# A change to a kernel

A Trainium2 kernel in raw Bass. Each change is traced through the code before it is run; then its result is given, and at the end why.

## The inputs

From the reference program:

~~~python
D_MODEL = 1024
BATCH = 1
SEQ = 512
DEPTH = 1
CHUNK = 64
MEM_LEN = 256
MIX_DIM = D_MODEL
GLA_HEADS = 4
GLA_DV = MIX_DIM // 2 // GLA_HEADS
GLA_DK = GLA_DV // 2
GLA_GATE_RANK = 16
GLA_TAU = 16.0
SB_HEADS = 8
SB_HD = MIX_DIM // 2 // SB_HEADS
SB_BLOCK = 128
MEM_HEADS = 4
MEM_HD = D_MODEL // MEM_HEADS
N_EXPERTS = 32
TOP_K = 4
D_EXPERT = D_MODEL
SWIGLU_LIMIT = 7.0
SWIGLU_ALPHA = 1.702
EXPERT_BLOCK = 128
EPS = 1e-5
Q_G = GLA_HEADS * GLA_DK
V_G = GLA_HEADS * GLA_DV
SB_W = SB_HEADS * SB_HD
IN_SPLITS = (Q_G, Q_G, V_G, GLA_GATE_RANK, V_G, SB_W, SB_W, SB_W)
IN_DIM = sum(IN_SPLITS)
IN_OFFSETS = tuple(int(v) for v in np.cumsum(IN_SPLITS)[:-1])
kernel_name = "hybrid_gla_stickbreak_moe_block"
_drawn_inputs = setup_inputs
def setup_inputs(seed: int = 0) -> dict:
    key = jax.random.key(seed)
    ks = jax.random.split(key, 24)
    def nrm(k, shape, scale):
        return jax.random.normal(k, shape, jnp.float32) * scale
    def gain(k, shape):
        return 1.0 + 0.05 * jax.random.normal(k, shape, jnp.float32)
    L = DEPTH
    return {
        'x': nrm(ks[0], (BATCH, SEQ, D_MODEL), 1.0),
        'mem': nrm(ks[1], (BATCH, MEM_LEN, D_MODEL), 1.0),
        'g_mix': gain(ks[2], (L, D_MODEL)),
        'w_in': nrm(ks[3], (L, D_MODEL, IN_DIM), D_MODEL ** -0.5),
        'w_gla_gate': nrm(ks[4], (L, GLA_GATE_RANK, Q_G), GLA_GATE_RANK ** -0.5),
        'b_gla_gate': nrm(ks[5], (L, Q_G), 0.5),
        'g_gla_head': gain(ks[6], (L, GLA_DV)),
        'w_out': nrm(ks[7], (L, MIX_DIM, D_MODEL), MIX_DIM ** -0.5),
        'g_mem_q': gain(ks[8], (L, D_MODEL)),
        'g_mem_kv': gain(ks[9], (L, D_MODEL)),
        'w_mq': nrm(ks[10], (L, D_MODEL, MEM_HEADS * MEM_HD), D_MODEL ** -0.5),
        'w_mk': nrm(ks[11], (L, D_MODEL, MEM_HEADS * MEM_HD), D_MODEL ** -0.5),
        'w_mv': nrm(ks[12], (L, D_MODEL, MEM_HEADS * MEM_HD), D_MODEL ** -0.5),
        'w_mo': nrm(ks[13], (L, MEM_HEADS * MEM_HD, D_MODEL), (MEM_HEADS * MEM_HD) ** -0.5),
        'g_ffn': gain(ks[14], (L, D_MODEL)),
        'w_router': nrm(ks[15], (L, D_MODEL, N_EXPERTS), D_MODEL ** -0.5),
        'b_router': nrm(ks[16], (L, N_EXPERTS), 0.01),
        'w_gu': nrm(ks[17], (L, N_EXPERTS, D_MODEL, 2 * D_EXPERT), D_MODEL ** -0.5),
        'b_gu': nrm(ks[18], (L, N_EXPERTS, 2 * D_EXPERT), 0.02),
        'w_down': nrm(ks[19], (L, N_EXPERTS, D_EXPERT, D_MODEL), D_EXPERT ** -0.5),
        'b_down': nrm(ks[20], (L, N_EXPERTS, D_MODEL), 0.02),
        'g_final': gain(ks[21], (D_MODEL,)),
    }
def setup_inputs(seed=0):
    import zlib
    import numpy as np
    out = dict(_drawn_inputs(seed))
    spreads = {}
    factors = {'b_gu': 5.846, 'b_down': 6.682}
    for name, (base, spread) in spreads.items():
        noise = np.random.default_rng([zlib.crc32(name.encode()), seed]).standard_normal(out[name].shape)
        drawn = base * np.exp(spread * noise) if base else spread * noise
        out[name] = __import__('jax').numpy.asarray(drawn.astype(out[name].dtype))
    for name, factor in factors.items():
        out[name] = (out[name] * factor).astype(out[name].dtype)
    return out
~~~

## The kernel

This version passes the check below. Parts that the changes do not touch are left out, as marked.

~~~python
from contextlib import ExitStack
import numpy as np
import concourse.bass as bass
from concourse import mybir
F32 = mybir.dt.float32
F32R = mybir.dt.float32r
I32 = mybir.dt.int32
U32 = mybir.dt.uint32
ALU = mybir.AluOpType
ACT = mybir.ActivationFunctionType
AX = mybir.AxisListType
P = 128
T = 512
TT = T // P
D = 1024
KT = D // P
M = 256
MT_ = M // P
# ... lines 19 to 23 left out
MEM_HEADS = 4
E = 32
# ... lines 26 to 36 left out
        self.names, self.bank, self.taker, self.before = [], {}, {}, {}
        self.last, self.next = {}, 0
    def add(self, name, taker, pool=tuple(range(8))):
        b = pool[self.next % len(pool)]
        self.next += 1
        self.before[name] = self.last.get(b)
        self.last[b] = name
        self.names.append(name)
        self.bank[name], self.taker[name] = b, taker
# ... lines 46 to 50 left out
FILL = [
# ... lines 52 to 55 left out
    [("U", 0), ("U", 1), ("rg", 1)], [("U", 2), ("U", 3), ("rg", 2)],
    [("rg", 3)], [("O", 0, 0), ("O", 0, 1)],
    [("O", 1, 0), ("O", 1, 1)], [],
    [], [],
]
DVE_FILL = {"kg", "gz", "U", "rg", "O"}
def plan_banks():
    plan = Banks()
    plan.add(("gcols",), "dve")
    for k in range(KT):
        plan.add(("hT", k), "act" if k % 2 else "dve")
    for j in range(4):
        plan.add(("qs", j), "act" if j % 2 else "dve")
    for j in range(4):
        plan.add(("ks", j), "act" if j % 2 else "dve")
    plan.add(("bgu",), "act")
    for i in range(TT):
        plan.add(("vs", i), "act" if i % 2 else "dve", pool=(6, 7))
    for h in range(SB_HEADS):
# ... lines 75 to 96 stand in the diff
        for hp in range(2):
            plan.add(("sc", i, hp), "act")
    for h in range(MEM_HEADS):
        for mt in range(MT_):
# ... lines 101 to 107 stand in the diff
    for k in range(KT):
        plan.add(("h3T", k), "act" if k % 2 else "dve")
    plan.add(("logitsT",), "dve")
    plan.add(("logits",), "dve")
    plan.add(("ranks",), "dve")
    plan.add(("gatesT",), "dve")
    for i in range(TT):
        for half in range(2):
            plan.add(("bd", i, half), "dve")
    return plan
SB_SEG = [(0, 0, 0), (1, 0, 512), (2, 0, 896), (2, 256, 1152)]
SB_COLS = 1280
def build(nc, x, mem, g_mix, w_in, w_gla_gate, b_gla_gate, g_gla_head, w_out, g_mem_q, g_mem_kv,
          w_mq, w_mk, w_mv, w_mo, g_ffn, w_router, b_router, w_gu, b_gu, w_down, b_down, g_final, out):
    plan = plan_banks()
    rows_dram = nc.dram_tensor("rows_scratch", [T, D], F32).ap()
    acc_dram = nc.dram_tensor("acc_scratch", [T + PADS, D], F32).ap()
    table_dram = nc.dram_tensor("table_scratch", [C * COLS, 2], F32).ap()
    with ExitStack() as ctx:
        def sb(name, shape, dt=F32):
            return ctx.enter_context(nc.sbuf_tensor(name, shape, dt))
        def sem(name):
            return ctx.enter_context(nc.semaphore(name))
# ... lines 131 to 143 stand in the diff
        q_at = nc.sbuf_base
        QGb = sb("QGb", [P, 1024])
# ... lines 146 to 150 left out
        before = sb("before", [P, P])
# ... lines 152 to 156 left out
        gcols = sb("gcols", [P, 4 * KT + 1])
# ... lines 158 to 164 left out
        bgu_rows = MIX[0:E, 0:4, :].rearrange("p a b -> p (a b)")
# ... lines 166 to 176 left out
        vg = VGb[:, :].rearrange("p (i c) -> p i c", i=TT)
        og = VGb[:, :].rearrange("p (i h d) -> p i h d", i=TT, h=4)
        rg = RGb[:, :].rearrange("p (i c) -> p i c", i=TT)
        qg = QGb[:, :].rearrange("p (j t) -> p j t", j=2)
        state = STb[:, :].rearrange("p (c j d) -> p c j d", c=N_CHUNKS, j=2)
# ... lines 182 to 188 stand in the diff
        probs = scratch[:, 0:4096].rearrange("p (i h m) -> p i h m", i=TT, h=MEM_HEADS)
        probsT = scratch[:, 4096:8192].rearrange("p (h m t) -> p h m t", h=MEM_HEADS, m=MT_)
        neg_max = QGb[:, 0:16]
        row_sum = QGb[:, 16:32]
        w_rt = QGb[:, 32:32 + KT * E].rearrange("p (k e) -> p k e", k=KT)
        b_rt = QGb[0:E, 288:289]
        logitsT = STb[0:E, 0:T]
# ... lines 196 to 237 left out
        x_rows = H[0:C, 0:2, :].rearrange("p a b -> p (a b)")
        y_rows = H[0:C, 2:4, :].rearrange("p a b -> p (a b)")
        g_fin = H[:, 4:6, :].rearrange("p a b -> p (a b)")
        fl = MIX[:, :, :].rearrange("p a b -> p (a b)")
        xsT = fl[:, 0:768].rearrange("p (k c) -> p k c", k=KT)
        act_f = fl[:, 768:1152].rearrange("p (k c) -> p k c", k=4)
# ... lines 244 to 249 stand in the diff
        act_lo = nc.alloc_sbuf_tensor_at("act_lo", [P, KT, C], F32R, offset=q_at)
        psum = ctx.enter_context(nc.psum_tensor("psum", [P, 8, 512], F32))
        def bank(name):
            return psum[:, plan.bank[name], :]
# ... lines 254 to 258 left out
        s_mem = sem("mem_rows_loaded")
        s_route_w = sem("router_weights_loaded")
# ... lines 261 to 266 stand in the diff
        s_act = sem("act_step")
        s_dve = sem("dve_step")
# ... lines 269 to 331 left out
        def wait_filled(eng, name):
            eng.wait_ge(s_full, plan.filled(name))
        def wait_emptied(eng, name):
            eng.wait_ge(s_act_took if plan.taker[name] == "act" else s_dve_took, plan.emptied(name))
        def cols(w, a, n=512):
            return w[0, :, a:a + n].rearrange("(k p) c -> p k c", p=P)
        def slot(s):
            return ring[:, s, :].rearrange("p (k c) -> p k c", k=KT)
        LOADS = [
            (0, cols(w_in, QS), None), (1, cols(w_in, KS), None), (2, cols(w_in, VS), None),
# ... lines 342 to 355 stand in the diff
        def chunk_source(e, what):
            if what == "gate0":
# ... lines 358 to 366 left out
        def chunk_place(s, what):
            if what.startswith("down"):
                return ring[:, s, :].rearrange("p (k c) -> p k c", k=4)
            return slot(s)
        block = ctx.enter_context(nc.Block())
        @block.sync
        def _(sp):
            for i in range(TT):
                sp.dma_start(X[:, i, :], x[0, i * P:(i + 1) * P, :]).then_inc(s_x[i], 16)
            for s, src, after in LOADS:
                if after is not None:
                    wait_filled(sp, after)
                sp.dma_start(slot(s), src).then_inc(s_w[s], 16)
            for s, what in ITEM:
                wait_filled(sp, SLOT_FREED[s])
# ... lines 382 to 394 left out
            for i in range(TT):
                sp.dma_start(X[:, i, :], acc_dram[i * P:(i + 1) * P, :]).then_inc(s_x[i], 16)
# ... lines 397 to 401 left out
        def _(pe):
            mm = nc.tensor.matmul
            def begin(name):
                b = plan.before[name]
                if b is not None:
                    wait_emptied(pe, b)
                return bank(name)
            def done(last):
                last.then_inc(s_full, 1)
            def contract(dst, lhs, rhs):
# ... lines 412 to 417 stand in the diff
            done(nc.tensor.transpose(b[:, 0:33], gain_rows, ident[0:33, 0:33]))
            def transpose_rows(stage, src, count):
                for k in range(KT):
                    b = begin((stage, k))
                    for i in range(TT):
                        if k == 0:
                            pe.wait_ge(s_xn, count + i + 1)
                        last = nc.tensor.transpose(b[:, i * P:(i + 1) * P],
                                                   src[:, i, k * P:(k + 1) * P], ident[:, :])
                    done(last)
# ... lines 428 to 430 left out
            for j in range(4):
                wait_slot(pe, 0, 1)
                b = begin(("qs", j))
                done(contract(b, lambda k: slot(0)[:, k, j * P:(j + 1) * P], lambda k: H[:, k, :]))
# ... lines 435 to 448 left out
            def fill(g):
# ... lines 450 to 495 left out
                elif kind == "U":
                    pe.wait_ge(s_kd, 1)
                    wait_emptied(pe, ("vg", 3))
# ... lines 499 to 551 left out
            for name in (("qs", 2), ("qs", 3), ("ks", 2), ("ks", 3), ("vs", 2), ("vs", 3)):
# ... lines 553 to 567 left out
            for f in range(4):
                b = begin(("gT", f))
# ... lines 570 to 588 stand in the diff
                for u in range(2):
                    for mi in range(MT_):
                        k = 2 * kk + u
# ... lines 592 to 621 stand in the diff
                for hp in range(2):
                    b = begin(("sc", i, hp))
                    for u in range(2):
                        h = 2 * hp + u
                        for dt in range(2):
                            last = mm(b[:, u * 256:(u + 1) * 256], lhsT=qmT[:, 2 * h + dt, i * P:(i + 1) * P],
                                      rhs=kmT[:, 2 * h + dt, :], start=dt == 0, stop=dt == 1)
                    done(last)
            pe.wait_ge(s_prob, TT)
            for h in range(MEM_HEADS):
                for mt in range(MT_):
                    b = begin(("pT", h, mt))
# ... lines 634 to 636 left out
                    done(last)
            for name in (("vm", 1, 0), ("vm", 1, 1)):
                wait_emptied(pe, name)
            for h in range(MEM_HEADS):
                for mt in range(MT_):
                    wait_emptied(pe, ("pT", h, mt))
                for dt in range(2):
                    b = begin(("oc", h, dt))
                    for mt in range(MT_):
                        o = h * 256 + dt * P
# ... lines 647 to 655 stand in the diff
            pe.wait_ge(s_route_w, 32)
            b = begin(("logitsT",))
            done(contract(b[0:E, :], lambda k: w_rt[:, k, :], lambda k: H[:, k, :]))
            wait_emptied(pe, ("logitsT",))
            b = begin(("logits",))
# ... lines 661 to 663 left out
            done(last)
            pe.wait_ge(s_picks, 1)
            b = begin(("ranks",))
            for i in range(TT):
                for i2 in range(i + 1):
                    mm(b[:, i * E:(i + 1) * E], lhsT=(before if i2 == i else ones)[:, :],
                       rhs=picks[:, i2, :], start=i2 == 0, stop=i2 == i)
            for i in range(TT):
                last = mm(b[:, TT * E:(TT + 1) * E], lhsT=ones[:, :], rhs=picks[:, i, :], start=i == 0,
# ... lines 673 to 729 left out
        def _(act):
# ... lines 731 to 737 left out
            act.dma_start(w_glr[:, :, :], cols(w_in, GLR, 16)).then_inc(s_small, 16)
# ... lines 739 to 741 left out
            def took(name, ins):
                assert plan.taker[name] == "act"
                ch_took[0] += 1
                assert plan.emptied(name) == ch_took[0], name
                ins.then_inc(s_act_took, 1)
# ... lines 747 to 750 left out
            def norm_rows(base, col):
                for i in range(TT):
                    base(i)
                    ch.link(go(xn[:, i, :], X[:, i, :], ACT.Square, accum_out=ssq[:, col + i:col + i + 1]))
                    ch.link(power_half(rstd[:, col + i:col + i + 1], ssq[:, col + i:col + i + 1], D))
                    go(xn[:, i, :], X[:, i, :], ACT.Copy,
                       scale=rstd[:, col + i:col + i + 1]).then_inc(s_xn, 1)
# ... lines 758 to 761 left out
            def scaled_by_gain(name, dst, gain, k):
                wait_filled(act, name)
                took(name, go(dst, bank(name), ACT.Copy, scale=gcols[:, gain * KT + k:gain * KT + k + 1]))
            wait_emptied(act, ("gcols",))
# ... lines 766 to 770 left out
            for j in (1, 3):
                wait_filled(act, ("ks", j))
# ... lines 773 to 778 left out
            def fill(g):
# ... lines 780 to 801 left out
                elif kind == "rg":
                    if g[1] > 0:
                        wait_emptied(act, ("rg", g[1] - 1))
                    go(silu_t, b, ACT.Exp, scale=-1.0).then_inc(s_rgexp, 1)
                elif kind == "O":
# ... lines 807 to 815 left out
                    if par == 1:
                        cs = slice(16 + 8 * tp, 24 + 8 * tp)
                        ch.link(go(rstd[:, cs], ssq[:, cs], ACT.Ln, bias=eps_col[:, :], scale=1.0 / P))
                        go(rstd[:, cs], rstd[:, cs], ACT.Exp, scale=-0.5).then_inc(s_ogr, 1)
            def sb_log(h):
                act.wait_ge(s_sbz, h + 1)
                if h >= 2:
                    wait_filled(act, ("av", h - 2))
# ... lines 824 to 828 left out
                ch.link(go(w, w, ACT.Exp, scale=-1.0))
                go(w, w, ACT.Ln, bias=one_col[:, :]).then_inc(s_sbln, 1)
            def sb_exp(h):
                act.wait_ge(s_sbsuf, h + 1)
                act.wait_ge(s_sbsp, h + 1)
                b0 = 3 * (h % 2)
                w = sb_w[h % 2]
# ... lines 836 to 841 stand in the diff
                for g in FILL[2 * h]:
                    fill(g)
                sb_exp(h)
                for g in FILL[2 * h + 1]:
# ... lines 846 to 859 stand in the diff
                ch.link(go(mem_junk, mem_rows[:, mi, :], ACT.Square, accum_out=ssq[:, 12 + mi:13 + mi]))
            ch.link(power_half(rstd[:, 12:14], ssq[:, 12:14], D))
            for mi in range(MT_):
                ins = go(mem_rows[:, mi, :], mem_rows[:, mi, :], ACT.Copy, scale=rstd[:, 12 + mi:13 + mi])
                if mi == 0:
                    ch.inc(ins)
# ... lines 866 to 888 stand in the diff
                    b = bank(("sc", i, hp))
                    for u in range(2):
# ... lines 891 to 895 left out
                            ch.inc(ins)
                    took(("sc", i, hp), ins)
# ... lines 898 to 906 stand in the diff
            norm_rows(res2, 8)
            for i in range(TT):
                act.wait_ge(s_xn, 2 * TT + i + 1)
                act.dma_start(rows_dram[i * P:(i + 1) * P, :], xn[:, i, :]).then_inc(s_rowsout, 16)
            for k in range(1, KT, 2):
                scaled_by_gain(("h3T", k), H[:, k, :], 3, k)
# ... lines 913 to 919 left out
            for i in range(TT):
                act.wait_ge(s_x2b, i + 1)
                act.dma_start(acc_dram[i * P:(i + 1) * P, :], X[:, i, :]).then_inc(s_accinit, 16)
            act.dma_start(g_fin, g_final.rearrange("(a d) -> a d", a=1).broadcast_to([P, D]))\
                .then_inc(s_gfin, 16)
            def item(t):
                first = isinstance(t, int)
                for half in range(2):
# ... lines 928 to 931 left out
                    for u in range(2):
                        go(wd_hi[:, 4 * half + 2 * u:4 * half + 2 * u + 2, :],
                           chunk_place(s, "down")[:, 2 * u:2 * u + 2, :], ACT.Copy).then_inc(s_whi, 1)
# ... lines 935 to 937 left out
                    go(sig_h, gate_h, ACT.Exp, scale=-ALPHA).then_inc(s_sig, 1)
                if not first:
                    act.wait_ge(s_yrow, t)
                go(gate_cur, table[:, bass.ds(t, 1), 1], ACT.Copy).then_inc(s_gcur, 1)
# ... lines 942 to 945 left out
                go(y_rows.rearrange("p (a b) -> p a b", a=2), psum[0:C, 6:8, :], ACT.Copy,
                   scale=gate_cur).then_inc(s_yrow, 1)
# ... lines 948 to 959 left out
        def _(dve):
# ... lines 961 to 963 left out
            def took(name, ins):
                assert plan.taker[name] == "dve"
                n_took[0] += 1
                assert plan.emptied(name) == n_took[0], name
                ins.then_inc(s_dve_took, 1)
            def copy_out(name, dst, scale=None):
                wait_filled(dve, name)
                if scale is None:
                    took(name, v.tensor_copy(dst, bank(name)))
                else:
                    took(name, v.tensor_scalar(dst, bank(name), scale, None, ALU.mult))
            wait_filled(dve, ("gcols",))
            took(("gcols",), v.tensor_copy(gcols[:, :], bank(("gcols",))[:, 0:33]))
# ... lines 977 to 995 left out
            def gla_gate(tp):
# ... lines 997 to 999 left out
                for i in (2 * tp, 2 * tp + 1):
                    for h in range(4):
                        c = 16 + 4 * i + h
                        ins = v.scalar_tensor_tensor(og[:, i, h, :], og[:, i, h, :], rstd[:, c:c + 1],
# ... lines 1004 to 1007 left out
            def fill(g):
                if plan.taker[g] != "dve":
                    if g == ("gs", 1):
                        for j in range(2):
                            wait_emptied(dve, ("gs", j))
                        for i in range(2):
                            ins = v.tensor_tensor(kd[:, 2 * i:2 * i + 2, :], kd[:, 2 * i:2 * i + 2, :],
# ... lines 1015 to 1035 left out
                elif kind == "gz":
                    j = g[1]
                    took(g, v.tensor_copy(log_a[:, 2 * j:2 * j + 2, :].rearrange("p i c -> p (i c)"), b))
                    if j == 1:
                        la = log_a.rearrange("p i c -> p (i c)")
                        dve.wait_ge(s_gzln, 1)
                        v.scalar_tensor_tensor(la, la, 0.0, KDb[:, :], ALU.min,
                                               ALU.subtract).then_inc(s_loga, 1)
                elif kind == "U":
# ... lines 1045 to 1048 left out
                    for step in range(4):
# ... lines 1050 to 1054 left out
                        else:
                            for j in range(2):
                                ins = v.scalar_tensor_tensor(
                                    state[:, c, j, :], state[:, c - 1, j, :],
                                    decay[:, j * 8 + c:j * 8 + c + 1], bb[:, j * P:(j + 1) * P],
                                    ALU.mult, ALU.add)
                                if j == 0:
                                    ch.inc(ins)
                        if step == 2:
                            took(prev, ins)
                            dve.wait_ge(s_dve_took, n_took[0])
                            ch.wait()
                        elif step == 3:
                            took(g, ins)
# ... lines 1069 to 1072 left out
                elif kind == "rg":
                    i = g[1]
                    dve.wait_ge(s_rgexp, i + 1)
# ... lines 1076 to 1081 stand in the diff
                for part in range(2):
                    for g in FILL[2 * h + part]:
                        fill(g)
                r = (h % 2) * 64
                wait_filled(dve, ("av", h))
# ... lines 1087 to 1123 stand in the diff
                ch.link(v.reciprocal(row_sum[:, 4 * i:4 * i + 4], row_sum[:, 4 * i:4 * i + 4]))
                v.tensor_tensor(probs[:, i, :, :], probs[:, i, :, :],
                                row_sum[:, 4 * i:4 * i + 4].unsqueeze(2).broadcast_to([P, 4, M]),
                                ALU.mult).then_inc(s_prob, 1)
            for i in range(TT):
                for hp in range(2):
                    wait_filled(dve, ("sc", i, hp))
                    c = 4 * i + 2 * hp
                    v.reduce_max(neg_max[:, c:c + 2],
                                 bank(("sc", i, hp)).rearrange("p (a b) -> p a b", a=2), AX.X,
                                 negate=True).then_inc(s_smax, 1)
                if i > 0:
                    normalize(i - 1)
# ... lines 1137 to 1145 stand in the diff
            dve.wait_ge(s_route_w, 32)
            took(("logitsT",), v.tensor_scalar(logitsT, bank(("logitsT",))[0:E, :], b_rt, None, ALU.add))
            wait_filled(dve, ("logits",))
            took(("logits",), v.tensor_copy(logits.rearrange("p i e -> p (i e)"), bank(("logits",))[:, 0:128]))
# ... lines 1150 to 1153 left out
            v.tensor_single_scalar(neg_v0, top_v[:, :, 0], -1.0, ALU.mult).then_inc(s_negv, 1)
# ... lines 1155 to 1228 left out
            def item(t):
# ... lines 1230 to 1238 left out
                for u in range(2):
                    ins = v.tensor_tensor(xsT[:, 4 * u:4 * u + 4, :],
# ... lines 1241 to 1248 left out
                for half in range(2):
# ... lines 1250 to 1271 left out
                    hi, lo = (a[:, 4 * half:4 * half + 4, :] for a in (act_hi, act_lo))
                    link(v.scalar_tensor_tensor(act_f, lin_h, 1.0, gate_h, ALU.add, ALU.mult))
                    link(v.tensor_copy(hi, act_f))
                    v.tensor_tensor(lo, act_f, hi.bitcast(F32), ALU.subtract).then_inc(s_actT, 1)
# ... lines 1276 to 1285 left out
            for i in range(TT):
                dve.wait_ge(s_fss, i + 1)
                v.scalar_tensor_tensor(xn[:, i, :], X[:, i, :], rstd[:, i:i + 1], g_fin, ALU.mult,
                                       ALU.mult).then_inc(s_fout, 1)
        @block.gpsimd
        def _(pool):
# ... lines 1292 to 1333 left out
            for h in range(SB_HEADS):
                pool.wait_ge(s_sba, h + 1)
                mask(sb_w[h % 2]).then_inc(s_sbam, 1)
# ... lines 1337 to 1343 stand in the diff
            ch.inc(g.iota(tokid, pattern=[[P, TT]], base=0, channel_multiplier=1, **imp))
            ch.link(g.memset(earlier_e, 1.0))
# ... lines 1346 to 1403 left out
~~~

## The check

Each version is built for the chip and then run in the instruction-level simulator with its race detector on. The run must end, and the outputs must be finite and agree with the reference within bounds. A version can fail by a data race, a semaphore race, a deadlock, NaN or inf, wrong values, a read of memory that it has not written, or a refusal by the build. The simulator fills memory that was never written with NaN and refuses most reads of bytes that still belong to an earlier tile.

## Change 1, to the kernel above

~~~diff
--- before.py
+++ after.py
@@ -75,22 +75,22 @@
         for part in (0, 1):
             for g in FILL[2 * h + part]:
                 plan.add(g, "dve" if g[0] in DVE_FILL else "act", pool=(6, 7))
-            if part == 1:
-                plan.add(("av", h), "dve", pool=(6, 7))
+        plan.add(("av", h), "dve", pool=(6, 7))
     for f in range(4):
-        plan.add(("gT", f), "act" if f % 2 else "dve")
+        plan.add(("gT", f), "dve")
     for i in range(TT):
-        for half in range(2):
-            plan.add(("y1", i, half), "dve")
+        plan.add(("y1", i, 0), "dve")
     for kk in range(4):
         plan.add(("mT", kk), "dve")
+    for i in range(TT):
+        plan.add(("y1", i, 1), "dve")
     for c in range(4):
         plan.add(("km", c), "act" if c % 2 else "dve")
     for mi in range(MT_):
         for half in range(2):
             plan.add(("vm", mi, half), "act" if half else "dve")
     for k in range(KT):
-        plan.add(("h2T", k), "act" if k % 2 else "dve")
+        plan.add(("h2T", k), "dve")
     for j in range(8):
         plan.add(("qm", j), "act" if j % 2 else "dve")
     for i in range(TT):
@@ -101,7 +101,7 @@
             plan.add(("pT", h, mt), "act" if mt else "dve")
     for h in range(MEM_HEADS):
         for dt in range(2):
-            plan.add(("oc", h, dt), "act" if dt else "dve")
+            plan.add(("oc", h, dt), "dve")
     for i in range(TT):
         for half in range(2):
             plan.add(("y2", i, half), "dve")
@@ -131,13 +131,16 @@
         ring = sb("ring", [P, 6, 4096])
         scratch = ring[:, 4:6, :].rearrange("p a b -> p (a b)")
         x_at = nc.sbuf_base
+        ring_at = x_at - 4 * 6 * 4096
         X = sb("X", [P, TT, D])
         A = sb("A", [P, 4096])
         h_at = nc.sbuf_base
         H = sb("H", [P, KT, T])
+        mix_at = nc.sbuf_base
         MIX = sb("MIX", [P, KT, T])
         v_at = nc.sbuf_base
         VSb = sb("VSb", [P, 2048])
+        vg_at = nc.sbuf_base
         VGb = sb("VGb", [P, 2048])
         RGb = sb("RGb", [P, 2048])
         STb = sb("STb", [P, 2048])
@@ -182,7 +185,6 @@
         gla_junk = MIX[:, 0, 0:P]
         mem_rows = VSb[:, :].rearrange("p (i d) -> p i d", i=MT_)
         mem_junk = STb[:, 0:D]
-        mT = VGb[:, :].rearrange("p (k m) -> p k m", k=KT)
         kmT = RGb[:, :].rearrange("p (k m) -> p k m", k=KT)
         vm = STb[:, :].rearrange("p (i d) -> p i d", i=MT_)
         qmT = A[:, :].rearrange("p (j t) -> p j t", j=8)
@@ -244,6 +246,11 @@
         gate_h = fl[:, 1536:1920].rearrange("p (k c) -> p k c", k=4)
         lin_h = fl[:, 1920:2304].rearrange("p (k c) -> p k c", k=4)
         sig_h = fl[:, 2304:2688].rearrange("p (k c) -> p k c", k=4)
+        ring_r = nc.alloc_sbuf_tensor_at("ring_split", [P, 6, 4096], F32R, offset=ring_at)
+        H_hi = nc.alloc_sbuf_tensor_at("H_hi", [P, KT, T], F32R, offset=h_at)
+        MIX_lo = nc.alloc_sbuf_tensor_at("MIX_lo", [P, KT, T], F32R, offset=mix_at)
+        mT_hi = nc.alloc_sbuf_tensor_at("mT_hi", [P, KT, M], F32R, offset=vg_at)
+        mT_lo = nc.alloc_sbuf_tensor_at("mT_lo", [P, KT, M], F32R, offset=q_at)
         wd_hi = nc.alloc_sbuf_tensor_at("wd_hi", [P, KT, D], F32R, offset=x_at)
         wd_lo = nc.alloc_sbuf_tensor_at("wd_lo", [P, KT, D], F32R, offset=v_at)
         act_hi = nc.alloc_sbuf_tensor_at("act_hi", [P, KT, C], F32R, offset=h_at + 3 * D * 4)
@@ -261,6 +268,10 @@
         s_bd = sem("b_down_loaded")
         s_gfin = sem("g_final_loaded")
         s_w = [sem(f"ring_slot_loaded_{s}") for s in range(6)]
+        s_chi = sem("chunk_hi_ready")
+        s_clo = sem("chunk_lo_ready")
+        s_ahi = sem("activation_hi_ready")
+        s_alo = sem("mix_tile_lo_ready")
         s_full = sem("psum_bank_filled")
         s_act_took = sem("bank_emptied_by_act")
         s_dve_took = sem("bank_emptied_by_dve")
@@ -342,14 +353,31 @@
             (3, cols(w_in, QG), None),
             (0, cols(w_in, VG), ("qs", 3)), (1, cols(w_in, RG), ("ks", 3)),
             (2, cols(w_out, 0), ("vs", 3)), (3, cols(w_out, 512), ("kg", 3)),
-            (0, cols(w_mk, 0), ("vg", 3)), (1, cols(w_mk, 512), ("rg", 3)),
-            (2, cols(w_mv, 0), ("y1", 3, 0)), (3, cols(w_mv, 512), ("y1", 3, 1)),
-            (0, cols(w_mq, 0), ("km", 1)), (1, cols(w_mq, 512), ("km", 3)),
-            (2, cols(w_mo, 0), ("vm", 1, 0)), (3, cols(w_mo, 512), ("vm", 1, 1)),
+            (4, cols(w_mk, 0), ("av", 7)), (2, cols(w_mk, 512), ("y1", 3, 0)),
+            (3, cols(w_mv, 0), ("y1", 3, 1)), (4, cols(w_mv, 512), ("km", 1)),
+            (2, cols(w_mq, 0), ("km", 3)), (3, cols(w_mq, 512), ("vm", 1, 0)),
+            (2, cols(w_mo, 0), ("qm", 3)), (3, cols(w_mo, 512), ("qm", 7)),
         ]
         LOADED = [sum(s == l[0] for l in LOADS) for s in range(6)]
-        SLOT_FREED = {0: ("qm", 3), 1: ("qm", 7), 2: ("y2", 3, 0), 3: ("y2", 3, 1),
+        SLOT_FREED = {0: ("y2", 3, 0), 1: ("y2", 3, 1), 2: ("y2", 3, 0), 3: ("y2", 3, 1),
                       4: ("oc", 3, 1), 5: ("oc", 3, 1)}
+        SPLITS = {
+            "out0": (2, 2, 0, ("vg", 3)), "out1": (3, 2, 1, ("rg", 3)),
+            "mk0": (4, 1, 5, ("av", 7)), "mk1": (2, 3, 0, ("y1", 3, 0)),
+            "mv0": (3, 3, 1, ("y1", 3, 1)), "mv1": (4, 2, 5, ("km", 1)),
+            "mq0": (2, 4, 0, ("km", 3)), "mq1": (3, 4, 1, ("vm", 1, 0)),
+            "mo0": (2, 5, 0, ("qm", 3)), "mo1": (3, 5, 1, ("qm", 7)),
+        }
+        SPLIT_ORDER = list(SPLITS)
+        def split_count(name, u):
+            return 2 * SPLIT_ORDER.index(name) + u + 1
+        def chunk_part(name, lo):
+            return ring_r[:, SPLITS[name][0 if lo else 2], :].rearrange("p (k c) -> p k c", k=KT)
+        HI_ORDER = ([("mix", 4), ("mix", 5), ("mix", 6)] + [("gT", f) for f in range(4)] + [("mix", 7)]
+                    + [("mT", k) for k in range(KT)] + [("h2T", k) for k in range(KT)]
+                    + [("oc", h, dt) for h in range(MEM_HEADS) for dt in range(2)])
+        def hi_count(name):
+            return HI_ORDER.index(name) + 1
         def wait_slot(eng, s, nth):
             eng.wait_ge(s_w[s], 16 * nth)
         ITEM = [(0, "gate0"), (1, "lin0"), (4, "gate1"), (5, "lin1"), (2, "down0"), (3, "down1")]
@@ -412,6 +440,16 @@
                 for k in range(KT):
                     last = mm(dst, lhsT=lhs(k), rhs=rhs(k), start=k == 0, stop=k == KT - 1)
                 return last
+            def contract_split(dst, lhs, rhs, order=range(KT), before_k=lambda n, k: None, last=True):
+                for n, k in enumerate(order):
+                    before_k(n, k)
+                    for j, (a, b) in enumerate(((0, 0), (0, 1), (1, 0))):
+                        ins = mm(dst, lhsT=lhs(a, k), rhs=rhs(b, k), start=n == 0 and j == 0,
+                                 stop=n == KT - 1 and j == 2)
+                return ins
+            def wait_split(name):
+                pe.wait_ge(s_chi, split_count(name, 1))
+                pe.wait_ge(s_clo, split_count(name, 1))
             pe.wait_ge(s_const, 1)
             pe.wait_ge(s_gain, 80)
             b = begin(("gcols",))
@@ -570,19 +608,20 @@
                 for i in range(TT):
                     last = nc.tensor.transpose(b[:, i * P:(i + 1) * P], og[:, i, f, :], ident[:, :])
                 done(last)
-            def project_out(stage, nth, order):
-                for i in range(TT):
-                    for half in range(2):
-                        wait_slot(pe, 2 + half, nth)
-                        b = begin((stage, i, half))
-                        for n, f in enumerate(order):
-                            last = mm(b, lhsT=MIX[:, f, i * P:(i + 1) * P], rhs=slot(2 + half)[:, f, :],
-                                      start=n == 0, stop=n == KT - 1)
-                        done(last)
-            wait_emptied(pe, ("av", 7))
-            for f in (2, 3):
-                wait_emptied(pe, ("gT", f))
-            project_out("y1", 2, (4, 5, 6, 7, 0, 1, 2, 3))
+            def project_out(stage, i, half, name, order=tuple(range(KT)), before_k=lambda n, k: None):
+                wait_split(name)
+                b = begin((stage, i, half))
+                done(contract_split(b, lambda lo, f: (MIX_lo if lo else H_hi)[:, f, i * P:(i + 1) * P],
+                                    lambda lo, f: chunk_part(name, lo)[:, f, :], order, before_k))
+            def mix_ready(n, f):
+                if f < 4:
+                    wait_emptied(pe, ("gT", f))
+                else:
+                    pe.wait_ge(s_ahi, hi_count(("mix", f)))
+                    pe.wait_ge(s_alo, f - 3)
+            MIX_ORDER = (4, 5, 6, 0, 1, 2, 3, 7)
+            for i in range(TT):
+                project_out("y1", i, 0, "out0", MIX_ORDER, mix_ready)
             pe.wait_ge(s_memn, 1)
             for kk in range(4):
                 b = begin(("mT", kk))
@@ -592,30 +631,36 @@
                         last = nc.tensor.transpose(b[:, u * 256 + mi * P:u * 256 + (mi + 1) * P],
                                                    mem_rows[:, mi, k * P:(k + 1) * P], ident[:, :])
                 done(last)
+            for i in range(TT):
+                project_out("y1", i, 1, "out1", MIX_ORDER)
+            def mem_part(lo):
+                return mT_lo if lo else mT_hi
             wait_emptied(pe, ("mT", 3))
             for c in range(4):
-                wait_slot(pe, c // 2, 3)
+                name = ("mk0", "mk1")[c // 2]
+                wait_split(name)
                 b = begin(("km", c))
                 for u in range(2):
-                    ct = 2 * c + u
-                    last = contract(b[:, u * 256:(u + 1) * 256],
-                                    lambda k: slot(ct // 4)[:, k, (ct % 4) * P:(ct % 4 + 1) * P],
-                                    lambda k: mT[:, k, :])
+                    ct = (2 * c + u) % 4
+                    last = contract_split(b[:, u * 256:(u + 1) * 256],
+                                          lambda lo, k: chunk_part(name, lo)[:, k, ct * P:(ct + 1) * P],
+                                          lambda lo, k: mem_part(lo)[:, k, :])
                 done(last)
             for mi in range(MT_):
                 for half in range(2):
-                    wait_slot(pe, 2 + half, 3)
+                    name = ("mv0", "mv1")[half]
+                    wait_split(name)
                     b = begin(("vm", mi, half))
-                    done(contract(b, lambda k: mT[:, k, mi * P:(mi + 1) * P],
-                                  lambda k: slot(2 + half)[:, k, :]))
+                    done(contract_split(b, lambda lo, k: mem_part(lo)[:, k, mi * P:(mi + 1) * P],
+                                        lambda lo, k: chunk_part(name, lo)[:, k, :]))
             transpose_rows("h2T", xn, TT)
-            for k in (6, 7):
-                wait_emptied(pe, ("h2T", k))
+            wait_emptied(pe, ("h2T", 7))
             for j in range(8):
-                wait_slot(pe, j // 4, 4)
+                name = ("mq0", "mq1")[j // 4]
+                wait_split(name)
                 b = begin(("qm", j))
-                done(contract(b, lambda k: slot(j // 4)[:, k, (j % 4) * P:(j % 4 + 1) * P],
-                              lambda k: H[:, k, :]))
+                done(contract_split(b, lambda lo, k: chunk_part(name, lo)[:, k, (j % 4) * P:(j % 4 + 1) * P],
+                                    lambda lo, k: (MIX_lo if lo else H_hi)[:, k, :]))
             for name in (("qm", 6), ("qm", 7), ("km", 2), ("km", 3)):
                 wait_emptied(pe, name)
             for i in range(TT):
@@ -647,9 +692,10 @@
                         last = mm(b, lhsT=vm[:, mt, o:o + P], rhs=probsT[:, h, mt, :],
                                   start=mt == 0, stop=mt == 1)
                     done(last)
-            for dt in range(2):
-                wait_emptied(pe, ("oc", 3, dt))
-            project_out("y2", 4, tuple(range(KT)))
+            for i in range(TT):
+                for half in range(2):
+                    project_out("y2", i, half, ("mo0", "mo1")[half],
+                                before_k=lambda n, f: wait_emptied(pe, ("oc", f // 2, f % 2)))
             transpose_rows("h3T", xn, 2 * TT)
             for k in (6, 7):
                 wait_emptied(pe, ("h3T", k))
@@ -836,6 +882,19 @@
                 ch.inc(go(w[:, 0:512], psum[:, b0, :], ACT.Exp))
                 go(w[:, 512:SB_COLS].rearrange("p (a b) -> p a b", a=2), psum[:, b0 + 1:b0 + 3, 0:384],
                    ACT.Exp).then_inc(s_sba, 1)
+            def split_hi(name, u):
+                s, nth, hi_slot, before_ = SPLITS[name]
+                wait_slot(act, s, nth)
+                wait_filled(act, before_)
+                go(chunk_part(name, 0)[:, 4 * u:4 * u + 4, :], slot(s)[:, 4 * u:4 * u + 4, :],
+                   ACT.Copy).then_inc(s_chi, 1)
+            def mix_hi(f):
+                wait_filled(act, ("rg", 3))
+                wait_emptied(act, ("av", 2 * (f - 4) + 1))
+                go(H_hi[:, f, :], MIX[:, f, :], ACT.Copy).then_inc(s_ahi, 1)
+            AFTER_LOG = {4: lambda: (split_hi("out0", 0), split_hi("out0", 1)),
+                         5: lambda: (mix_hi(4), mix_hi(5), split_hi("out1", 0)),
+                         6: lambda: (mix_hi(6), split_hi("out1", 1))}
             sb_log(0)
             sb_log(1)
             for h in range(SB_HEADS):
@@ -846,14 +905,15 @@
                     fill(g)
                 if h + 2 < SB_HEADS:
                     sb_log(h + 2)
-            for f in (1, 3):
+                if h in AFTER_LOG:
+                    AFTER_LOG[h]()
+            for f in range(4):
                 wait_filled(act, ("gT", f))
-                took(("gT", f), go(MIX[:, f, :], bank(("gT", f)), ACT.Copy, scale=gcols[:, 4 * KT:4 * KT + 1]))
+                go(H_hi[:, f, :], bank(("gT", f)), ACT.Copy, scale=gcols[:, 4 * KT:4 * KT + 1])\
+                    .then_inc(s_ahi, 1)
+            mix_hi(7)
             wait_filled(act, ("av", 7))
             act.dma_start(mem_rows, mem[0].rearrange("(i p) d -> p i d", p=P)).then_inc(s_mem, 16)
-            wait_filled(act, ("O", 1, 1))
-            act.dma_start(w_rt, w_router[0].rearrange("(k p) e -> p k e", p=P)).then_inc(s_route_w, 16)
-            act.dma_start(b_rt, b_router[0, :].rearrange("(e a) -> e a", a=1)).then_inc(s_route_w, 16)
             act.wait_ge(s_mem, 16)
             wait_filled(act, ("O", 1, 1))
             for mi in range(MT_):
@@ -866,23 +926,44 @@
             ins.then_inc(s_memn, 1)
             def res1(i):
                 act.wait_ge(s_res, i + 1)
-            norm_rows(res1, 4)
-            for c in (1, 3):
+            def split_chunk_hi(name):
+                split_hi(name, 0)
+                split_hi(name, 1)
+            def km_out(c):
                 wait_filled(act, ("km", c))
                 took(("km", c), go(kmT[:, 2 * c:2 * c + 2, :].rearrange("p a b -> p (a b)"),
                                    bank(("km", c)), ACT.Copy))
+            split_chunk_hi("mk0")
+            wait_filled(act, ("mT", 0))
+            for k in range(KT):
+                wait_filled(act, ("mT", k // 2))
+                go(mT_hi[:, k, :], bank(("mT", k // 2))[:, (k % 2) * 256:(k % 2) * 256 + 256], ACT.Copy,
+                   scale=gcols[:, 2 * KT + k:2 * KT + k + 1]).then_inc(s_ahi, 1)
+            split_chunk_hi("mk1")
+            norm_rows(res1, 4)
+            split_chunk_hi("mv0")
+            km_out(1)
+            split_chunk_hi("mv1")
+            km_out(3)
+            split_chunk_hi("mq0")
             for mi in range(MT_):
                 wait_filled(act, ("vm", mi, 1))
                 took(("vm", mi, 1), go(vm[:, mi, 512:1024], bank(("vm", mi, 1)), ACT.Copy))
             wait_filled(act, ("mT", 3))
             for q in range(TT):
                 act.dma_start(bdown[q * E:(q + 1) * E, :], b_down[0]).then_inc(s_bd, 16)
-            for k in range(1, KT, 2):
-                scaled_by_gain(("h2T", k), H[:, k, :], 1, k)
-            wait_filled(act, ("h2T", 7))
+            for k in range(KT):
+                wait_filled(act, ("h2T", k))
+                go(H_hi[:, k, :], bank(("h2T", k)), ACT.Copy, scale=gcols[:, KT + k:KT + k + 1])\
+                    .then_inc(s_ahi, 1)
+            act.dma_start(w_rt, w_router[0].rearrange("(k p) e -> p k e", p=P)).then_inc(s_route_w, 16)
+            act.dma_start(b_rt, b_router[0, :].rearrange("(e a) -> e a", a=1)).then_inc(s_route_w, 16)
+            split_chunk_hi("mq1")
             for j in (1, 3, 5, 7):
                 wait_filled(act, ("qm", j))
                 took(("qm", j), go(qmT[:, j, :], bank(("qm", j)), ACT.Copy, scale=1.0 / 16.0))
+                if j == 5:
+                    split_chunk_hi("mo0")
             for i in range(TT):
                 for hp in range(2):
                     act.wait_ge(s_smax, 2 * i + hp + 1)
@@ -898,9 +979,11 @@
             for h in range(MEM_HEADS):
                 wait_filled(act, ("pT", h, 1))
                 took(("pT", h, 1), go(probsT[:, h, 1, :], bank(("pT", h, 1)), ACT.Copy))
+            split_chunk_hi("mo1")
             for h in range(MEM_HEADS):
-                wait_filled(act, ("oc", h, 1))
-                took(("oc", h, 1), go(MIX[:, 2 * h + 1, :], bank(("oc", h, 1)), ACT.Copy))
+                for dt in range(2):
+                    wait_filled(act, ("oc", h, dt))
+                    go(H_hi[:, 2 * h + dt, :], bank(("oc", h, dt)), ACT.Copy).then_inc(s_ahi, 1)
             def res2(i):
                 act.wait_ge(s_res, TT + i + 1)
             wait_filled(act, ("y2", 0, 0))
@@ -1076,6 +1159,21 @@
                     ch.link(v.tensor_scalar_add(silu_t, silu_t, 1.0))
                     ch.link(v.reciprocal(silu_t, silu_t))
                     took(g, v.tensor_tensor(rg[:, i, :], b, silu_t, ALU.mult))
+            def split_lo(name, u):
+                dve.wait_ge(s_chi, split_count(name, u))
+                s, nth = SPLITS[name][0:2]
+                wait_slot(dve, s, nth)
+                ks = slice(4 * u, 4 * u + 4)
+                v.tensor_tensor(chunk_part(name, 1)[:, ks, :], slot(s)[:, ks, :],
+                                chunk_part(name, 0)[:, ks, :].bitcast(F32), ALU.subtract)\
+                    .then_inc(s_clo, 1)
+            def mix_lo(f):
+                dve.wait_ge(s_ahi, hi_count(("mix", f)))
+                v.tensor_tensor(MIX_lo[:, f, :], MIX[:, f, :], H_hi[:, f, :].bitcast(F32),
+                                ALU.subtract).then_inc(s_alo, 1)
+            AFTER_SOFTPLUS = {4: lambda: (split_lo("out0", 0), split_lo("out0", 1)),
+                              5: lambda: (mix_lo(4), mix_lo(5), split_lo("out1", 0)),
+                              6: lambda: (mix_lo(6), split_lo("out1", 1))}
             sb_softplus(0)
             sb_softplus(1)
             for h in range(SB_HEADS):
@@ -1087,37 +1185,59 @@
                 took(("av", h), v.tensor_copy(MIX[r:r + 64, 4 + h // 2, :], bank(("av", h))[r:r + 64, :]))
                 if h + 2 < SB_HEADS:
                     sb_softplus(h + 2)
-            for f in (0, 2):
-                copy_out(("gT", f), MIX[:, f, :], gcols[:, 4 * KT:4 * KT + 1])
-            def add_residual(stage):
-                for i in range(TT):
-                    for half in range(2):
-                        wait_filled(dve, (stage, i, half))
-                        o = half * 512
-                        ins = v.tensor_tensor(X[:, i, o:o + 512], X[:, i, o:o + 512],
-                                              bank((stage, i, half)), ALU.add)
-                        took((stage, i, half), ins)
+                if h in AFTER_SOFTPLUS:
+                    AFTER_SOFTPLUS[h]()
+            def rest(dst, src, gain, hi, name):
+                dve.wait_ge(s_ahi, hi_count(name))
+                return v.scalar_tensor_tensor(dst, src, gain, hi.bitcast(F32), ALU.mult, ALU.subtract)
+            for f in range(4):
+                wait_filled(dve, ("gT", f))
+                took(("gT", f), rest(MIX_lo[:, f, :], bank(("gT", f)), gcols[:, 4 * KT:4 * KT + 1],
+                                     H_hi[:, f, :], ("gT", f)))
+            mix_lo(7)
+            def add_residual(stage, i, half):
+                wait_filled(dve, (stage, i, half))
+                o = half * 512
+                took((stage, i, half), v.tensor_tensor(X[:, i, o:o + 512], X[:, i, o:o + 512],
+                                                       bank((stage, i, half)), ALU.add))
+                if half == 1:
                     dve.wait_ge(s_dve_took, n_took[0])
                     dve.sem_inc(s_res, 1)
-            add_residual("y1")
+            def split_chunk_lo(name):
+                split_lo(name, 0)
+                split_lo(name, 1)
+            def km_out(c):
+                copy_out(("km", c), kmT[:, 2 * c:2 * c + 2, :].rearrange("p a b -> p (a b)"))
+            for i in range(TT):
+                add_residual("y1", i, 0)
+            split_chunk_lo("mk0")
             for kk in range(4):
                 wait_filled(dve, ("mT", kk))
                 for u in range(2):
                     k = 2 * kk + u
-                    ins = v.tensor_scalar(mT[:, k, :], bank(("mT", kk))[:, u * 256:(u + 1) * 256],
-                                          gcols[:, 2 * KT + k:2 * KT + k + 1], None, ALU.mult)
+                    ins = rest(mT_lo[:, k, :], bank(("mT", kk))[:, u * 256:(u + 1) * 256],
+                               gcols[:, 2 * KT + k:2 * KT + k + 1], mT_hi[:, k, :], ("mT", k))
                     if u == 0:
                         ch.inc(ins)
                 took(("mT", kk), ins)
-            for c in (0, 2):
-                copy_out(("km", c), kmT[:, 2 * c:2 * c + 2, :].rearrange("p a b -> p (a b)"))
-            for mi in range(MT_):
-                copy_out(("vm", mi, 0), vm[:, mi, 0:512])
-            for k in range(0, KT, 2):
-                copy_out(("h2T", k), H[:, k, :], gcols[:, KT + k:KT + k + 1])
-            wait_filled(dve, ("h2T", 7))
+            for i in range(TT):
+                add_residual("y1", i, 1)
+            split_chunk_lo("mk1")
+            km_out(0)
+            split_chunk_lo("mv0")
+            km_out(2)
+            split_chunk_lo("mv1")
+            copy_out(("vm", 0, 0), vm[:, 0, 0:512])
+            split_chunk_lo("mq0")
+            copy_out(("vm", 1, 0), vm[:, 1, 0:512])
+            for k in range(KT):
+                wait_filled(dve, ("h2T", k))
+                took(("h2T", k), rest(MIX_lo[:, k, :], bank(("h2T", k)), gcols[:, KT + k:KT + k + 1],
+                                      H_hi[:, k, :], ("h2T", k)))
+            split_chunk_lo("mq1")
             for j in (0, 2, 4, 6):
                 copy_out(("qm", j), qmT[:, j, :], 1.0 / 16.0)
+            split_chunk_lo("mo0")
             def normalize(i):
                 for hp in range(2):
                     wait_emptied(dve, ("sc", i, hp))
@@ -1137,9 +1257,15 @@
             normalize(TT - 1)
             for h in range(MEM_HEADS):
                 copy_out(("pT", h, 0), probsT[:, h, 0, :])
+            split_chunk_lo("mo1")
             for h in range(MEM_HEADS):
-                copy_out(("oc", h, 0), MIX[:, 2 * h, :])
-            add_residual("y2")
+                for dt in range(2):
+                    wait_filled(dve, ("oc", h, dt))
+                    took(("oc", h, dt), rest(MIX_lo[:, 2 * h + dt, :], bank(("oc", h, dt)), 1.0,
+                                             H_hi[:, 2 * h + dt, :], ("oc", h, dt)))
+            for i in range(TT):
+                for half in range(2):
+                    add_residual("y2", i, half)
             for k in range(0, KT, 2):
                 copy_out(("h3T", k), H[:, k, :], gcols[:, 3 * KT + k:3 * KT + k + 1])
             wait_filled(dve, ("logitsT",))
@@ -1337,7 +1463,6 @@
                 if h + 2 < SB_HEADS:
                     mask_softplus(h + 2)
             wait_filled(pool, ("y2", 0, 0))
-            wait_filled(pool, ("y2", 0, 0))
             imp = dict(allow_small_or_imprecise_dtypes=True)
             ch.inc(g.iota(iota_e, pattern=[[1, E]], base=0, channel_multiplier=0, **imp))
             ch.inc(g.iota(iota_o, pattern=[[1, 32]], base=0, channel_multiplier=0, **imp))
~~~

### Trace

1. Hunks in order.
- Plan: ("av", h) moved; gT, h2T, oc all taken by dve; ("y1", i, 1) now after mT.
- SBUF: offsets `ring_at`, `mix_at`, `vg_at`; view `mT` removed.
- New F32R aliases `ring_r`, `H_hi`, `MIX_lo`, `mT_hi` (VGb), `mT_lo` [P,8,256] at `q_at`.
- Semaphores `s_chi`, `s_clo`, `s_ahi`, `s_alo`.
- LOADS use slots 2, 3, 4; SLOT_FREED, SPLITS, HI_ORDER.
- PE: `contract_split`, `wait_split`, `project_out`, `mix_ready`; y1, km, vm, qm, y2 run on split operands.
- ACT: `split_hi`, `mix_hi`, hi copies of gT, mT, h2T, oc; router DMAs moved later.
- DVE: `split_lo`, `mix_lo`, `rest`, per-half `add_residual`.
- Pool: a duplicate wait removed.

2. Load counts. Slot 2: VS, out0, mk1, mq0, mo0 give nth 2, 3, 4, 5. Slot 3: QG, out1, mv0, mq1, mo1 give 2, 3, 4, 5. Slot 4: mk0 1, mv1 2. All agree with SPLITS. Each reload waits for the fill of the previous reader: mk1 after ("y1",3,0), mv0 after ("y1",3,1), mv1 after ("km",1), mq0 after ("km",3), mq1 after ("vm",1,0), mo0 after ("qm",3), mo1 after ("qm",7). Matmuls complete in program order (the Trainium skill, TensorE: Matmul & The Clock Gate), so each fill covers the earlier readers.

3. Slots 4 and 5 are `scratch`. mk0 lands there after ("av",7); which earlier views use `scratch` is left out. `probs` (slot 4) is written by ACT after the ("qm", j) fills, and `probsT` (slot 5) after the pT fills. The last PE reader of mv1 is ("vm",1,1), filled earlier, so that reuse is ordered.

4. `s_chi` and `s_clo` order. ACT issues out0 (h=4), out1 (h=5, 6), mk0, mk1, mv0, mv1, mq0, mq1, mo0, mo1. DVE issues the same sequence, equal to SPLIT_ORDER; counts run 1 to 20, one incrementing engine each. `s_ahi`: mix 4, 5, 6 give 1 to 3, gT 4 to 7, mix 7 gives 8, mT 9 to 16, h2T 17 to 24, oc 25 to 32, as HI_ORDER lists. `mix_ready` waits `s_alo >= f - 3`, with f=4 giving 1 and f=7 giving 4, matching the four `mix_lo` calls.

5. Taker order, checked by the asserts in `took`. DVE: gT 0..3, y1 half 0, mT 0..3, y1 half 1, km 0, km 2, vm (0,0), (1,0), h2T 0..7, qm even, pT, oc, y2. That is the plan order. ACT: km 1, km 3, vm (·,1), qm odd. This also agrees, so the asserts hold.

6. Is there a cycle among ACT, DVE and PE after av 7? DVE `split_chunk_lo("mk0")` needs ACT mk0, which follows the mem norm and needs only a load after ("av",7). ACT mT copies need mT fills. Default-pool banks rotate over 8, so mT kk follows gT kk, already taken. ACT mk1 needs ("y1",3,0). `norm_rows(res1, 4)` needs DVE y1 half 1, which comes after DVE mT, which needs ACT mT hi, issued earlier. km needs mk0 and mk1 lo, both before `km_out(0)`. DVE mv0 lo needs ACT mv0 after `norm_rows`, whose residuals precede it. mq0 needs ("km",3). mo0 hi, after j=5, needs ("qm",3); DVE mo0 lo follows qm 6, which needs mq1, issued before. The chain has no back edge.

7. In the head loop: `AFTER_LOG[4]` waits ("vg",3) filled, `AFTER_LOG[5]` waits ("rg",3) filled. The printed FILL rows are indices 8 to 15 if 16 rows end the list, so ("rg",3) is FILL[10], h=5 part 0, and ACT has handled it before `AFTER_LOG[5]`. `mix_hi(6)` at h=6 waits ("av",5) emptied, which DVE does in its h=5 trip. DVE's hook at h waits only on ACT's hook at h, which needs `s_sbz` of h+3 from PE lines left out; ACT's `sb_log(h+2)` precedes DVE's `sb_softplus(h+2)` already, so the hook adds little.

8. PSUM reads by two engines. The Trainium skill, PSUM — Partial Sum Buffer, warns that ACT and DVE reading one bank and quadrant together collide. For gT, h2T and oc, `rest` waits `s_ahi >= hi_count(name)`, so DVE reads after ACT's only read. For mT the bank holds two halves. ACT reads bank ("mT",0) for k=0 (count 9), then k=1 (count 10). DVE for k=0 waits only `s_ahi >= 9` and reads columns 0:256 of that bank while ACT may be reading columns 256:512. Nothing orders the pair; the same holds for kk=1, 2, 3 (counts 11/12, 13/14, 15/16). `wait_filled(act, ("mT", 0))` does not help. Does something delay DVE? Before it stands `split_chunk_lo("mk0")`, waiting on ACT mk0, which directly precedes ACT's mT copies, so no wait reaches count 10. This is an unordered same-bank access by two engines.

9. Same-engine read after write on DVE. `took(("av", 7), v.tensor_copy(MIX[64:128, 7, :] ...))` is followed later by `mix_lo(7)` reading MIX[:,7]. It waits `s_ahi >= 8`, and `mix_hi(7)` waited `wait_emptied(act, ("av", 7))`, so the order is carried through ACT. In-place `MIX_lo` over `MIX` follows the hi copy. `split_lo` overwrites the slot after `s_chi` for the same u.

10. `mT_lo` size: 8×256×4 = 8192 bytes at `q_at`, while `QGb` is [P,1024] = 4096 bytes. It runs 4096 bytes past QGb. `act_lo` at the same offset is 8×96×4 = 3072 bytes (C = 768/8), inside QGb. The allocations after QGb are left out, except `before` [P,P] and `gcols`. Whether the overrun reaches live data depends on those lines; `kd`/`KDb` may sit there, and that is not shown. `qg` is dead after ("O",1,1), which precedes the mT fills.

11. Router DMAs write `w_rt` in QGb[:, 32:288], inside `mT_lo`, whose last PE reader is ("vm",1,1). ACT waits for that fill and for h2T 7 before issuing them. `neg_max` is written after the sc fills. Both are ordered.

12. H reuse. `mix_hi` writes H after ("rg",3) filled; ACT's gT hi copies follow it. h2T hi writes follow ("h2T",k) filled, after y1. oc hi and lo follow oc fills, after qm. h3T writes H after its fill, which follows y2. `mT_hi` overwrites `og`, last read by the gT transposes, filled before mT. `MIX_lo[:,0]` overlaps `gla_junk`, written by ACT before its gT copies, whose `s_ahi` count DVE waits on.

13. Removed waits: `wait_emptied(pe, ("av",7))` is replaced by `s_ahi`/`s_alo` for f=7. `wait_emptied(pe, ("h2T",7))` covers DVE, and through `rest` ACT. y1 half 1 has no `before_k`, but half 0 already passed every wait on PE.

14. Weighing. Counts, taker order and slot reuse close, and no deadlock appears. The unordered ACT and DVE reads of each mT bank (step 8) exist on every schedule as a missing edge, and come during the first mT evacuation. The `mT_lo` overrun (step 10) starts at k=4, later, and rests on unseen lines. The bank conflict ranks first, so a data race is expected, with a pass possible only if read-against-read in one bank goes unflagged.

Verdict before the run: it fails with a data race (chance of passing: 30 in 100).

### Result

The version failed with a data race.

~~~text
PsumBankConflict: PSUM bank conflict (core 0): DVE READ(psum) and the earlier Activation READ(psum) both use PSUM bank 2, partitions 0-31, and nothing orders them: the earlier instruction is Activation instruction #144 and engine DVE is only synchronized with Activation instructions through #143.
Prior Instruction I-3002 : ACT Activation wait:S[psum_bank_filled]>=67 out=[dt.float32r@mT_hi_52_set+256:[[2048, 128], [1, 256]]] in=[dt.float32@psum_set+1280:[[4096, 128], [1, 256]], 0, dt.float32@gcols_set+17:[[33, 128], [1, 1]], 0] func=ActivationFunctionType.Copy  update:S[activation_hi_ready]++1
Current Instruction I-3563 : DVE TensorScalarPtr wait:S[activation_hi_ready]>=9 out=[dt.float32r@mT_lo_53_set:[[2048, 128], [1, 256]]] in=[dt.float32@psum_set+1024:[[4096, 128], [1, 256]], dt.float32@gcols_set+16:[[33, 128], [1, 1]], dt.float32@mT_hi_52_set:[[2048, 128], [1, 256]]] op0=AluOpType.mult reverse0=False op1=AluOpType.subtract reverse1=False apply_transpose=False is_tensor_scalar_addr=False is_scalar_tensor_tensor=True is_tensor_tensor_scan=False negate_second_output=False  update:S[dve_step]++1
~~~

## Trying a fix

Step 8 found this fault. I-3002 is ACT's copy for k=1, Activation #144, reading columns 256:512 of bank 2. I-3563 is DVE's `rest` for k=0, whose wait for `activation_hi_ready` >= 9 reaches only #143. The last `s_ahi` count of each bank is needed.

~~~diff
--- before.py
+++ after.py
@@ -1217,5 +1217,5 @@
                     k = 2 * kk + u
                     ins = rest(mT_lo[:, k, :], bank(("mT", kk))[:, u * 256:(u + 1) * 256],
-                               gcols[:, 2 * KT + k:2 * KT + k + 1], mT_hi[:, k, :], ("mT", k))
+                               gcols[:, 2 * KT + k:2 * KT + k + 1], mT_hi[:, k, :], ("mT", 2 * kk + 1))
                     if u == 0:
                         ch.inc(ins)
~~~

DVE now waits for 10, 12, 14 and 16 before its first read of the four banks, so both ACT reads precede it. ACT reaches each count after one bank fill and needs nothing from that DVE evacuation, so no cycle appears. The gT, h2T and oc banks have one ACT read each and need no edit. The remaining risk is a hidden fault: `mT_lo` runs 4096 bytes past `QGb`, over buffers that are likely dead by then. Chance of passing: 77 in 100.

The patched version passed the check.

The run confirms that counts 10, 12, 14 and 16 order both ACT reads of each mT bank before DVE's first; the patched version was not run on a chip. The patch cures the fault. It gives up only the overlap of DVE's first read with ACT's second, which the bank forbids, and no printed line needs the same mend. "likely dead by then" guesses at left-out lines, and the pass does not prove it.

## Why change 1 failed

The rule, from the Trainium skill, PSUM — Partial Sum Buffer, and enforced by the message: two engines that access one bank and quadrant at the same time collide, read against read and at disjoint columns included. Before the change only DVE read the mT banks. By that page a chip whose two reads overlap raises `PSUM_COLLISION` and the colliding readers mostly get wrong data (not run).

The trace in hindsight. The verdict before the run was right, by the real cause, and step 8 decided it. Steps 3, 7 and 10 rested on left-out lines: earlier users of `scratch`, the FILL indices and PE's `s_sbz` lines, and what lies after `QGb`, where `kd`/`KDb` was a guess. Step 12 did too, in naming ACT as the writer of `gla_junk`, whose write is not printed. Step 7 is false in two details that did not decide the case: at h=6 no `sb_log(h+2)` runs, so ACT's hook does not need `s_sbz` of h+3 there, and DVE's hooks also wait for the slot's load in `split_lo`. Its claim that ACT's `sb_log(h+2)` precedes DVE's `sb_softplus(h+2)` rests on the left-out body of `sb_softplus`. The result settles the doubt of step 14: read against read in one bank is flagged. The patched version keeps the `mT_lo` overrun, the loads into slot 4 and the head-loop hooks, so none of them fails this check.

To carry over. When a change lets ACT and DVE both read one PSUM bank and one of them reads it in several column pieces, check that every pair of their reads in one quadrant is ordered, whichever columns they take. Where the other engine reads second, as here, its first read may wait for the count of the last piece; the count of the piece with the same columns leaves the later pieces unordered.
